# A change to a kernel

A Trainium2 kernel in raw Bass. Each change is traced through the code before it is run; then its result is given, and at the end why.

## The inputs

From the reference program:

~~~python
D_MODEL = 1024
BATCH = 1
SEQ = 512
DEPTH = 2
LRU_WIDTH = D_MODEL
LRU_BLOCKS = 8
LRU_BLOCK_W = LRU_WIDTH // LRU_BLOCKS
CONV_W = 4
LRU_C = 8.0
MLA_HEADS = 8
QK_NOPE = 128
QK_ROPE = 64
QK_HEAD = QK_NOPE + QK_ROPE
V_HEAD = D_MODEL // MLA_HEADS
Q_RANK = 256
KV_RANK = 128
ROPE_THETA = 10000.0
Q_BLOCK = 128
D_FF = -(-8 * D_MODEL // (3 * 256)) * 256
EPS = 1e-6
D_IN = LRU_WIDTH + Q_RANK + KV_RANK + QK_ROPE + 2 * D_MODEL
IN_SPLIT_POINTS = (LRU_WIDTH,
                   LRU_WIDTH + Q_RANK,
                   LRU_WIDTH + Q_RANK + KV_RANK,
                   LRU_WIDTH + Q_RANK + KV_RANK + QK_ROPE,
                   LRU_WIDTH + Q_RANK + KV_RANK + QK_ROPE + D_MODEL)
DEPTH_2 = 1
D_MIX = D_MODEL
MLSTM_WIDTH = D_MIX // 2
MLSTM_HEADS = 4
MLSTM_HEAD_DIM = MLSTM_WIDTH // MLSTM_HEADS
MLSTM_CHUNK = 64
CONV_WIDTH = 4
POOL_WIDTH = D_MIX - MLSTM_WIDTH
POOL_WINDOWS = (2, 4, 8, 16)
POOL_GROUPS = len(POOL_WINDOWS)
N_EXPERTS = 32
TOP_K = 4
def setup_inputs(seed=0):
    out = dict(first_inputs(seed))
    for name, value in second_inputs(seed + 1).items():
        if name != "x":
            out[name + "_2"] = value
    return out
def setup_inputs(seed=0):
    import zlib
    import numpy as np
    out = dict(_drawn_inputs(seed))
    spreads = {}
    factors = {'lru_ba': 8.0,
     'lru_bx': 4.388,
     'q_norm_g': 8.0,
     'kv_norm_g': 5.631,
     'ig_b_2': 64.0,
     'b_gate_2': 8.0,
     'b_up_2': 24.771,
     'b_down_2': 8.0,
     'head_norm_g_2': 2.855}
    for name, (base, spread) in spreads.items():
        noise = np.random.default_rng([zlib.crc32(name.encode()), seed]).standard_normal(out[name].shape)
        drawn = base * np.exp(spread * noise) if base else spread * noise
        out[name] = __import__('jax').numpy.asarray(drawn.astype(out[name].dtype))
    for name, factor in factors.items():
        out[name] = (out[name] * factor).astype(out[name].dtype)
    return out
~~~

## The kernel

This version passes the check below. Parts that the changes do not touch are left out, as marked.

~~~python
from contextlib import ExitStack
import numpy as np
import concourse.bass as bass
from concourse import mybir
F32 = mybir.dt.float32
F32R = mybir.dt.float32r
BF16 = mybir.dt.bfloat16
I32 = mybir.dt.int32
U32 = mybir.dt.uint32
ACT = mybir.ActivationFunctionType
ALU = mybir.AluOpType
AX = mybir.AxisListType
P = 128
D = 1024
S = 512
KD = D // P
NT = S // P
DEPTH = 2
HEADS = 8
NOPE, ROPE = 128, 64
QR, KVR = 256, 128
DFF = 2816
NF = DFF // P // 2
C_Q = D
C_KV = D + QR
C_KR = C_KV + KVR
C_GA = C_KR + ROPE
C_GB = C_GA + D
# ... lines 29 to 35 stand in the diff
K_MASK, K_TRI, K_LT = 390, 518, 646
K_INV, K_I32, K_I48 = 774, 790, 822
K_I64 = 892
NK = 1020
RAW_SLOTS, W_SLOTS = 4, 3
ADA_CHUNKS = 6 * D // 256
SLOT = 2048
class Signals:
    def __init__(self, nc, ctx, names, at, tag=""):
        self.sem = {n: ctx.enter_context(nc.semaphore(n + tag)) for n in names.split()}
        self.count = {n: 0 for n in self.sem}
        self.at, self.known = at, dict(at)
    def inc(self, name, number=None, also=(), n=1):
        self.count[name] += n
        for key in [(name, number), *also]:
            self.at[key] = (name, self.count[name])
        return self.sem[name], n
    def event(self, name, number=None):
        sem, value = self.known[name, number] if self.known else (next(iter(self.sem)), 1)
        return self.sem[sem], value
    def last(self, name):
        return self.sem[name], self.count[name]
# ... lines 58 to 66 left out
    for half in range(2):
# ... lines 68 to 80 left out
        self.sg, self.l, self.chunks, self.prev, self.used, self.hi = sg, l, chunks, prev, used, hi
# ... lines 82 to 129 left out
def column_sums(pe, out, sq, one, first, last):
    for t in range(NT):
        ins = pe.matmul(out[:, t:t + 1], sq[:, t * P:(t + 1) * P], one[:, 0:1], start=first and t == 0, stop=last, skip_group_check=True)
    return ins
def spread(pe, out, cols, ident):
    for t in range(NT):
        ins = pe.matmul(out[:, t * P:(t + 1) * P], cols[:, t:t + 1].broadcast_to([P, P]), ident, start=True, stop=True)
    return ins
def log1p(v, sg, sem, out, u, s, p):
    v.tensor_scalar(s, u, 2.0, None, ALU.add).then_inc(*sg.inc(sem))
    v.wait_ge(*sg.last(sem))
    v.reciprocal(s, s).then_inc(*sg.inc(sem))
# ... lines 142 to 151 left out
        v.tensor_scalar(out, out, 1.0 / n, None, ALU.add).then_inc(*sg.inc(sem))
        v.wait_ge(*sg.last(sem))
    v.scalar_tensor_tensor(out, out, 2.0, s, ALU.mult, ALU.mult).then_inc(*sg.inc(sem))
# ... lines 155 to 161 stand in the diff
        sp.wait_ge(*L.prev.sg.event("vec_used"))
    sp.dma_start(m["vec"][:], W["vecs"][l]).then_inc(*sg.inc("vec_in", n=16))
    by_k = lambda name: W[name][l].rearrange("(k p) n -> p k n", p=P)
# ... lines 165 to 169 left out
    for n, (kind, i, _) in enumerate(L.chunks):
# ... lines 171 to 173 left out
        if n == 4:
            if L.prev:
                sp.wait_ge(*L.prev.sg.event("acc", FIRST_GROUP["fo", 2 * KD - 1]))
# ... lines 177 to 194 left out
        elif kind == "uq":
            parts = []
            for k in range(2):
                dst = raw[:, k * 1024:(k + 1) * 1024].rearrange("p (h n) -> p h n", h=4)
                src = w_uq[:, k, 4 * i:4 * i + 4, :]
# ... lines 200 to 209 left out
        else:
            half, j = divmod(i, KD)
            parts = [(raw[:, 0:NF * P].rearrange("p (k n) -> p k n", k=NF),
                      w_fo[:, half * NF:(half + 1) * NF, j * P:(j + 1) * P])]
        for dst, src in parts:
            sp.dma_start(dst, src).then_inc(*sg.inc(f"raw_in{slot}", also=[("raw", n)], n=16))
# ... lines 216 to 220 left out
SCALE = (NOPE + ROPE) ** -0.5
def layer_act(act, L, after, start, m, b):
    K, X, HH, sg = m["K"], m["X"], m["HH"], L.sg
    fed = [AHEAD if L.prev else 0]
# ... lines 225 to 227 left out
            fed[0] += 1
    def square(t, k):
# ... lines 230 to 235 stand in the diff
        elif L.prev:
            act.wait_ge(*L.prev.sg.event("stat", 2))
        else:
            act.wait_ge(*start.event("st_stat", KD - 1))
        out, sums = (m["rc"], b[4][:, 0:NT]) if t or L.prev else (m["rstd"], b[4][:])
        act.activation(out[:], sums, ACT.Sqrt, bias=K[:, eps:eps + 1], scale=1.0 / D).then_inc(*sg.inc("act_root", t))
        scale, shift = (8, 0) if t == 0 else (32, 24)
        act.wait_ge(*sg.event("ada_out", t))
        for k in range(KD):
            if t == 0 and not L.prev and k in (0, 4):
                feed(k // 4)
            act.wait_ge(*sg.event("dve_h", ("n", t, k)))
            if k >= 2:
                act.wait_ge(*sg.event("hl", (t, k - 2)))
            h = dict(scale=m["mod"][:, scale + k:scale + k + 1], bias=m["mod"][:, shift + k:shift + k + 1])
            act.activation(m["nh"][:, k % 2, :], m["nt"][:, k % 2, :], ACT.Identity, **h)
            act.activation(HH[:, k, :], m["nt"][:, k % 2, :], ACT.Identity, **h).then_inc(*sg.inc("act_hi", ("h", t, k)))
    norm(0, K_E6)
    act.wait_ge(*sg.event("absa"))
    act.activation(m["sm"][:, 8:16], m["sm"][:, 0:8], ACT.Exp, scale=-1.0).then_inc(*sg.inc("act_out", "expa"))
# ... lines 256 to 333 left out
    for h in range(-2, HEADS):
        if 0 <= h + 1 < HEADS:
            for q in Q_ORDER:
# ... lines 337 to 340 left out
                act.activation(m["P2"][:, (h + 1) % 2, P_AT[q]:P_AT[q] + w], score_bank(b, q), ACT.Exp,
                                       bias=m["nm"][:, n % 8:n % 8 + 1], scale=SCALE,
# ... lines 343 to 370 left out
    for q in range(2 * NF):
        half, j = divmod(q, NF)
# ... lines 373 to 392 left out
def layer_dve(v, L, after, start, m, b):
    f = lambda t: t.bitcast(F32)
    K, X, HH, HL, vec, mod, sg = m["K"], m["X"], m["HH"], m["HL"], m["vec"], m["mod"], L.sg
# ... lines 396 to 429 left out
    def norm(t):
        v.wait_ge(*sg.event("act_root", t))
        if t or L.prev:
            root = b[4]
            v.reciprocal(m["rc"][:], m["rc"][:]).then_inc(*sg.inc("dve_out", ("rc", t), also=[("rc", t)]))
            v.wait_ge(*sg.event("spread", t))
        else:
            root = m["rstd"]
# ... lines 438 to 448 left out
                v.tensor_tensor(HL[:, k - 1, :], m["nh"][:, (k - 1) % 2, :], f(HH)[:, k - 1, :],
                                ALU.subtract).then_inc(*sg.inc("dve_lo", ("h", t, k - 1), also=[("hl", (t, k - 1))]))
# ... lines 451 to 458 left out
    sm, hb = m["sm"], m["hb"]
# ... lines 460 to 553 left out
    for h in range(-2, HEADS):
        if 0 <= h + 1 < HEADS:
            for q in Q_ORDER:
                n = 4 * (h + 1) + q
                one = lambda t: m[t][:, n % 8:n % 8 + 1]
# ... lines 559 to 561 left out
                v.tensor_reduce(one("mx"), score_bank(b, q), AX.X, ALU.max).then_inc(*sg.inc("step_dve"))
                v.wait_ge(*sg.last("step_dve"))
                v.tensor_scalar(one("nm"), one("mx"), -SCALE, None, ALU.mult).then_inc(*sg.inc("dve_max", n, also=[("max", n)] + [("max", n - 2)] * (q == 2)))
        if h + 2 < HEADS:
# ... lines 566 to 569 left out
            v.tensor_tensor(m["qa"][:, a % 2, :], b[4][:], m["T"][:], ALU.mult).then_inc(*sg.inc("dve_qa", a, also=[("qa", a)]))
        if 0 <= h + 1 < HEADS:
            for q in Q_ORDER:
                n, w = 4 * (h + 1) + q, (q + 1) * P
                one = lambda t: m[t][:, n % 8:n % 8 + 1]
                v.wait_ge(*sg.event("act_exp", n))
                v.reciprocal(one("rec"), one("sum")).then_inc(*sg.inc("step_dve"))
                v.wait_ge(*sg.last("step_dve"))
                pp = m["P2"][:, (h + 1) % 2, P_AT[q]:P_AT[q] + w]
                v.tensor_scalar(pp, pp, one("rec"), None, ALU.mult).then_inc(*sg.inc("dve_p", n, also=[("p", n)]))
        if h >= 0:
            for kb in (2, 3):
# ... lines 582 to 585 left out
                v.tensor_copy(m["PT"][:, T_AT[kb]:T_AT[kb] + w], b[5 + kb % 2][:, 0:w]).then_inc(*sg.inc("dve_pt", (h, kb), also=[("pt", (h, kb))]))
# ... lines 587 to 589 left out
                feed(W_INDEX["out", h - 6])
            v.wait_ge(*sg.event("o", h))
            v.scalar_tensor_tensor(m["to"][:], m["tgb"][:, h, :], 1.0, b[7][:], ALU.add, ALU.mult).then_inc(*sg.inc("step_dve"))
# ... lines 593 to 598 stand in the diff
            k = (i * count + j) % KD
            v.wait_ge(*sg.event("acc", g + j))
            v.scalar_tensor_tensor(X[:, k, :], b[(g + j) % 4][:], mod[:, gain + k:gain + k + 1], X[:, k, :],
                                           ALU.mult, ALU.add).then_inc(*sg.inc("dve_free", g + j, also=[("free", g + j), *also]))
# ... lines 603 to 608 stand in the diff
    norm(1)
    for q in range(2 * NF):
        half, j = divmod(q, NF)
# ... lines 612 to 623 left out
        v.tensor_tensor(m["hidl"][:, j, :], fh, f(m["hidh"])[:, j, :], ALU.subtract).then_inc(*sg.inc("dve_lo", ("ff", q), also=[("ffl", q)]))
        if j == NF - 1:
            if half == 0 and not L.prev:
                v.wait_ge(*sg.event("ada_col", 15))
                modulate(b[7], 40, 48, ("vec_used", None))
            for jj in range(KD):
                feed(W_INDEX["fo", half * KD + jj] + 2)
                if half:
                    v.wait_ge(*sg.event("dve_free", FIRST_GROUP["fo", jj]))
                if half and jj == KD - 1:
# ... lines 634 to 639 stand in the diff
    one = K[:, K_ONE:K_ONE + P]
    def bank(g):
        if g >= 4:
            pe.wait_ge(*sg.event("free", g - 4))
        elif L.prev:
            pe.wait_ge(*L.prev.sg.event("free", GROUPS + g - 4))
        return b[g % 4]
# ... lines 647 to 657 stand in the diff
    def ada_columns(kind, i):
        r = L.ada_after.get((kind, i))
        if r is None:
# ... lines 661 to 665 left out
        for j in range(2):
            c = 2 * chunk + j
            ins = pe.matmul(b[7 if which == "own" else 6][:, c:c + 1], m["acc"][:, r % 2, j * P:(j + 1) * P], one[:, 0:1], start=True, stop=True)
        ins.then_inc(*sg.inc("pe_step", also=[("ada_col", r)]))
    def dense(kind, i, xh=HH, xl=HL, norm=None):
        n, g = W_INDEX[kind, i], FIRST_GROUP[kind, i]
        hi, lo = weights(n)
        for j in range(2):
            out = bank(g + j)
            for k in range(KD):
                c = k * 256 + j * P
                if norm is not None and j == 0:
                    pe.wait_ge(*sg.event("hl", (norm, k)))
                ins = split3(pe, out[:], hi[:, c:c + P], lo[:, c:c + P], xh[:, k, :], xl[:, k, :], k == 0, k == KD - 1)
            ins.then_inc(*sg.inc("pe_step", also=[("acc", g + j), *([("w_used", n)] if j else [])]))
# ... lines 681 to 716 left out
        ins = split3(pe, out[:], m["ckvh"][:, tok], m["ckvl"][:, tok], ukv_hi[:, c:c + 512], ukv_lo[:, c:c + 512], True, True)
# ... lines 718 to 723 left out
    for h in range(-2, HEADS):
# ... lines 725 to 737 left out
        if h + 2 < HEADS:
# ... lines 739 to 751 left out
            ins.then_inc(*sg.inc("pe_step", also=[("qr_acc", a)]))
# ... lines 753 to 755 left out
            ins.then_inc(*sg.inc("pe_step", also=[("kn_acc", a), *([("w_used", W_INDEX["uq", 0])] if a == 3 else []), *([("w_used", W_INDEX["uq", 1]), ("w_used", W_INDEX["ukv", 0])] if a == 7 else [])]))
        if h >= 0:
            for kb in range(4):
# ... lines 759 to 763 left out
                for q in range(kb, 4):
                    pe.wait_ge(*sg.event("p", 4 * h + q))
                    c = P_AT[q] + kb * P
                    ins = pe.transpose(b[5 + kb % 2][:, (q - kb) * P:(q - kb + 1) * P], m["P2"][:, h % 2, c:c + P], K[:, K_ID:K_ID + P])
                ins.then_inc(*sg.inc("pe_step", also=[("t", (h, kb))]))
# ... lines 769 to 774 left out
                                start=(kb == 0), stop=(kb == 3))
            ins.then_inc(*sg.inc("pe_step", also=[("o", h)]))
# ... lines 777 to 785 stand in the diff
            dense("fi", half * NF + j, norm=None if half or j else 1)
        for j in range(KD):
            i = half * KD + j
# ... lines 789 to 791 left out
            pe.wait_ge(*sg.event("ffl", half * NF + NF - 1))
            for k in range(NF):
                c = k * P
# ... lines 795 to 803 stand in the diff
    K = m["K"]
    if who == "sp":
        engine.dma_start(K[:], W["consts"][:, 0:K_KEPT]).then_inc(*sg.inc("st_k", n=16))
        engine.dma_start(m["mask0"][:], W["consts"][:, K_MASK:K_MASK + P]).then_inc(*sg.inc("st_k", n=16))
# ... lines 808 to 814 left out
    if who == "dve":
# ... lines 816 to 819 left out
        v.tensor_copy(m["idb"][:], K[:, K_ID:K_ID + P])
# ... lines 821 to 841 left out
        for t in range(0, 8):
            engine.wait_ge(*sg.event("st_xt", t))
            dst = m["X"][:, t, :]
# ... lines 845 to 897 left out
def tensors(nc, ctx):
    m = {}
    def at(name, kib, shape, dtype=F32):
        m[name] = nc.alloc_sbuf_tensor_at(name, [shape[0], *shape[1:]], dtype, offset=BASE + int(kib * KB))
# ... lines 902 to 939 left out
    at("fth", 172, [P, 2, S])
    at("fh", 176, [P, 2, S])
# ... lines 942 to 947 stand in the diff
    at("ang", 180, [P, S])
    at("rot", 182, [P, S])
# ... lines 950 to 955 left out
    o = up(int(202.125 * KB) + K_KEPT * 4)
    mix_tensors(at, o)
# ... lines 958 to 966 stand in the diff
BASE = 16512
def program(nc, W, at):
    with ExitStack() as ctx:
# ... lines 970 to 973 left out
        for l in range(DEPTH):
            sg = Signals(nc, ctx, LAYER_SIGNALS, at.setdefault(f"layer{l}", {}), f"_{l}")
            layers.append(Part(sg, l, layer_chunks(l), layers[-1] if l else None, "raw_used", "w_hi"))
        mix = Signals(nc, ctx, MIX_SIGNALS, at.setdefault("mix", {}))
        mixed = Part(mix, DEPTH, [(*c, True) for c in MIX_CHUNKS], layers[-1], "mix_used", "mix_hi")
# ... lines 979 to 982 left out
        W = dict(W, h2tok=nc.dram_tensor("h2_by_token", (S, D), F32).ap(),
                 ybuf=nc.dram_tensor("expert_results", ((MAXB + 1) * BLK, D), F32).ap(),
                 terms=nc.dram_tensor("bias_terms", (3, 96, D), BF16).ap())
# ... lines 986 to 995 left out
        def blocks(eng, who):
            eng.wait_ge(*route.event("bei"))
            return eng.value_load(m["bei"][0:1, NB:NB + 1], min_val=1, max_val=MAXB)
        def zero_results(pool, first, count):
            with pool.Fori(0, count) as i:
                rows = W["ybuf"][bass.ds((first + i) * BLK, BLK), :].rearrange("t (h n d) -> (t h) n d", h=2, d=P)
                zero = m["zero"][:].rearrange("p (o d) -> p o d", o=1).broadcast_to([P, NT, P])
# ... lines 1003 to 1043 left out
def constants():
    K = np.zeros((P, NK), np.float32)
    i = np.arange(P)
    K[:, K_ID:K_ID + P] = np.eye(P)
# ... lines 1048 to 1050 left out
    half = ROPE // 2
    K[:, K_INVF] = (np.float64(10000.0) ** (-(np.arange(half) * 2) / ROPE)).astype(np.float32)[i % half]
    K[:, K_SG] = np.where((i >= 64) & (i < 96), -1.0, 1.0)
    K[:, K_PH] = np.where(i < 64, np.pi / 2, 0.0)
    K[:, K_TRI:K_TRI + P] = i[None, :] >= i[:, None]
# ... lines 1056 to 1060 left out
    K[:, K_E6], K[:, K_E5] = 1e-6, 1e-5
    return K
def columns(v):
# ... lines 1064 to 1070 stand in the diff
    for at, name in ((V2_FIN, "final_norm_g"), (V2_N1, "norm1_g_2"), (V2_CW, "conv_w_2"), (V2_HN, "head_norm_g_2"),
                     (V2_PS, "pool_scale_2"), (V2_N2, "norm2_g_2")):
        c = columns(i[name])
        v[:, at:at + c.shape[1]] = c
# ... lines 1075 to 1078 left out
    v[:, V2_PM] = p % EXPERTS
# ... lines 1080 to 1085 left out
EXPERTS, TOP = 32, 4
BLK = 64
MAXB = S * TOP // BLK + EXPERTS
MIN_BLOCKS = S * TOP // BLK
V2_FIN, V2_N1, V2_CW, V2_HN, V2_PS, V2_N2, V2_IG, V2_FG, V2_TOK, V2_PM, V2_HALF = 0, 8, 16, 48, 52, 56, 64, 65, 66, 70, 71
NV2 = 72
# ... lines 1092 to 1094 left out
BESIDE_AT = {x: n for n, x in enumerate(sum(BESIDE, []))}
# ... lines 1096 to 1098 left out
def mix_groups():
    first, g = {}, 0
    for c in MIX_CHUNKS:
        first[c] = g
# ... lines 1103 to 1109 stand in the diff
    f = lambda t: t.bitcast(F32)
    K, X, HH, HL, vec = m["K"], m["X"], m["HH"], m["HL"], m["vec2"]
    one = K[:, K_ONE:K_ONE + P]
    CC = len(MIX_CHUNKS)
    if who == "sp":
        sp = engine
        w_in, w_out = [W[n][0].rearrange("(k p) n -> p k n", p=P) for n in ("w_in_2", "w_out_2")]
# ... lines 1117 to 1123 stand in the diff
                sp.wait_ge(*sg.event("pre", 7))
                sp.dma_start(m["pw"][:], W["pool_w_2"][0].rearrange("g c d -> c g d")).then_inc(*sg.inc("mix_small", "pw", n=16))
                sp.dma_start(m["wr"][:], W["w_router_2"][0].rearrange("(k p) e -> p k e", p=P)).then_inc(*sg.inc("mix_router", n=16))
                sp.dma_start(m["brow"][:], W["b_router_2"].broadcast_to([P, EXPERTS])).then_inc(*sg.inc("mix_router", also=[("router", None)], n=16))
            for e in L.raw_free(n):
                sp.wait_ge(*e)
            src = w_out[:, :, i * 256:(i + 1) * 256] if kind == "out" else \
                w_in[:, :, MIX_COLUMN[kind] + i * 256:MIX_COLUMN[kind] + i * 256 + 256]
            sp.dma_start(m["RAW"][:, L.raw(n), :].rearrange("p (k n) -> p k n", k=KD), src).then_inc(*sg.inc(f"mix_raw{L.raw(n)}", also=[("raw", n)], n=16))
        return
    if who == "pool":
        pool = engine
        pool.wait_ge(*sg.event("hl", KD - 1))
        for i, name in enumerate(("b_gate_2", "b_up_2", "b_down_2")):
            pool.dma_start(m["bf"][:, i, :], W[name][0].rearrange("e (q n) -> (e q) n", q=4)).then_inc(*sg.inc("mix_bias", also=[("bias", None)], n=16))
        pool.wait_ge(*sg.event("bias"))
        for j in range(3):
# ... lines 1141 to 1144 left out
            if j < 2:
                pool.tensor_tensor(m["bf"][:], m["bf"][:], m["bt"][:, j], ALU.subtract).then_inc(*sg.inc("mix_split", also=[("rest", j)]))
# ... lines 1147 to 1149 left out
    if who == "act":
        act = engine
        fed = [AHEAD]
        def feed(upto):
# ... lines 1154 to 1171 stand in the diff
        tanh_n = 0
        for n, (kind, i) in enumerate(MIX_CHUNKS):
            feed(n + 2)
            g = MIX_FIRST[kind, i]
            if kind == "qk":
                for j in range(2):
# ... lines 1178 to 1180 left out
                    act.activation(m["xpad"][:, j, 3:3 + S], b[(g + j) % 4][:], ACT.Copy).then_inc(*sg.inc("mix_free_act", also=[("free", g + j)]))
                for j in range(2):
# ... lines 1183 to 1185 left out
                    act.activation(m["stm"][:, j, :], m["qk"][:, 2 * i + j, :], ACT.Tanh, scale=0.5).then_inc(*sg.inc("mix_out_act", also=[("qkt", 2 * i + j)]))
            elif kind == "v":
                for j in range(4):
                    act.wait_ge(*sg.event("acc", g + j))
                    act.activation(m["v2"][:, j, 2 * i:2 * i + 2, 0:MD], b[(g + j) % 4][:, 0:256].rearrange("p (h c) -> p h c", h=2), ACT.Copy).then_inc(*sg.inc("mix_free_act", also=[("free", g + j)]))
                if i == 0:
                    act.wait_ge(*sg.event("row_abs"))
                    act.activation(m["row"][0:4, 2, :], m["row"][0:4, 1, :], ACT.Exp, scale=-1.0).then_inc(*sg.inc("mix_out_act", also=[("row_exp", None)]))
                else:
                    act.wait_ge(*sg.event("row_m"))
                    act.activation(m["row"][0:4, 2, :], m["row"][0:4, 1, :], ACT.Exp, scale=-1.0).then_inc(*sg.inc("mix_out_act", also=[("row_em", None)]))
# ... lines 1197 to 1236 left out
        act.activation(m["rs16"][:], m["vv"][:], ACT.Sqrt, bias=K[:, K_E5:K_E5 + 1]).then_inc(*sg.inc("mix_out_act", also=[("rs_root", None)]))
        act.wait_ge(*sg.event("rs"))
        for h in range(MH):
# ... lines 1240 to 1242 left out
            ins.then_inc(*sg.inc("mix_out_act", also=[("hn_act", h)]))
        for h in range(MH):
            act.wait_ge(*sg.event("ym", h))
            act.activation(HH[:, h, :], m["hm"][:, h, :], ACT.Copy).then_inc(*sg.inc("mix_out_act", also=[("ymh", h)]))
        def square(k):
            act.wait_ge(*sg.event("x2", k))
            if k >= 2:
                act.wait_ge(*sg.event("rsq_used", k - 2))
            act.activation(m["sq"][:, k % 2, :], X[:, k, :], ACT.Square).then_inc(*sg.inc("mix_out_act", also=[("rsq", k)]))
# ... lines 1252 to 1258 left out
    if who == "dve":
        v = engine
        fed = [AHEAD]
        def feed(upto):
# ... lines 1263 to 1292 stand in the diff
            g = MIX_FIRST[kind, i]
            if kind == "gate":
                v.wait_ge(*sg.event("acc", g))
                v.tensor_scalar(row(0), b[g % 4][0:4, :], vec[0:4, V2_IG:V2_IG + 1], None, ALU.add).then_inc(*sg.inc("mix_free_dve", also=[("free", g)]))
                v.wait_ge(*sg.event("acc", g + 1))
                v.tensor_scalar(row(5), b[(g + 1) % 4][0:4, :], vec[0:4, V2_FG:V2_FG + 1], None, ALU.add).then_inc(*sg.inc("mix_free_dve", also=[("free", g + 1)]))
                v.wait_ge(*sg.event("free", g + 1))
                v.tensor_scalar(row(3), row(5), -1.0, None, ALU.mult).then_inc(*sg.inc("mix_dve"))
                v.wait_ge(*sg.last("mix_dve"))
                v.tensor_tensor(row(1), row(5), row(3), ALU.max).then_inc(*sg.inc("mix_out_dve", also=[("row_abs", None)]))
            elif kind == "qk":
                for j in range(2):
                    blk = 2 * i + j
                    pre, pad = m["qk"][:, blk, :], m["xpad"][:, j, :]
                    cw = lambda t: vec[:, V2_CW + 8 * t + blk:V2_CW + 8 * t + blk + 1]
                    v.wait_ge(*sg.event("free", g + j))
                    v.tensor_scalar(pre, pad[:, 0:S], cw(0), None, ALU.mult).then_inc(*sg.inc("mix_dve"))
                    v.wait_ge(*sg.last("mix_dve"))
                    v.scalar_tensor_tensor(pre, pad[:, 1:1 + S], cw(1), pre, ALU.mult, ALU.add).then_inc(*sg.inc("mix_dve"))
                    v.wait_ge(*sg.last("mix_dve"))
                    v.scalar_tensor_tensor(pre, pad[:, 2:2 + S], cw(2), pre, ALU.mult, ALU.add).then_inc(*sg.inc("mix_dve"))
                    v.wait_ge(*sg.last("mix_dve"))
                    v.scalar_tensor_tensor(pre, pad[:, 3:3 + S], cw(3), pre, ALU.mult, ALU.add).then_inc(*sg.inc("mix_out_dve", also=[("pre", blk)]))
                for j in range(2):
                    blk = 2 * i + j
                    v.wait_ge(*sg.event("qkt", blk))
                    v.scalar_tensor_tensor(m["qk"][:, blk, :], m["stm"][:, j, :], 1.0, m["qk"][:, blk, :], ALU.add, ALU.mult).then_inc(*sg.inc("mix_out_dve", also=[("qk_done", blk)]))
# ... lines 1320 to 1322 left out
                v.tensor_scalar(row(3), row(3), 0.0, None, ALU.max).then_inc(*sg.inc("mix_dve"))
                v.wait_ge(*sg.last("mix_dve"))
                v.tensor_tensor(row(3), row(3), row(1), ALU.add).then_inc(*sg.inc("mix_dve"))
                v.wait_ge(*sg.last("mix_dve"))
                v.tensor_scalar(row(3), row(3), -1.0, None, ALU.mult).then_inc(*sg.inc("mix_dve"))
# ... lines 1328 to 1330 left out
                v.tensor_tensor_scan(row(4), row(6), row(3), 0.0, ALU.mult, ALU.add).then_inc(*sg.inc("mix_dve"))
                v.wait_ge(*sg.last("mix_dve"))
                v.tensor_tensor(row(0), row(0), row(4), ALU.subtract).then_inc(*sg.inc("mix_dve"))
                v.wait_ge(*sg.last("mix_dve"))
                v.tensor_tensor_scan(row(5), row(0), row(0), 0.0, ALU.max, ALU.max).then_inc(*sg.inc("mix_dve"))
                v.wait_ge(*sg.last("mix_dve"))
                v.tensor_tensor(row(1), row(4), row(5), ALU.add).then_inc(*sg.inc("mix_out_dve", also=[("row_m", None)]))
# ... lines 1338 to 1348 left out
                v.tensor_copy(m["gcol"][:], b[5][:, 0:32]).then_inc(*sg.inc("mix_out_dve", also=[("gcol", None)]))
# ... lines 1350 to 1358 left out
        def pooled(gi):
            v.wait_ge(*sg.event("emptied", ("u", gi)))
            u = src = m["upad"][:, gi % 2, :]
            for d in range(gi + 1):
                to = m["spad"][:, d % 2, :]
                v.tensor_tensor(to[:, 16:16 + S], src[:, 16:16 + S], src[:, 16 - (1 << d):16 - (1 << d) + S], ALU.add).then_inc(*sg.inc("mix_dve"))
                v.wait_ge(*sg.last("mix_dve"))
                src = to
# ... lines 1367 to 1371 left out
            v.tensor_tensor(pl[:, 0:w], src[:, 16:16 + w], m["inv"][:, 0:w], ALU.mult).then_inc(*sg.inc("mix_dve"))
            v.wait_ge(*sg.last("mix_dve"))
            v.tensor_tensor(pl[:, 0:w], pl[:, 0:w], u[:, 16:16 + w], ALU.subtract).then_inc(*sg.inc("mix_out_dve", also=[("pooled", gi)]))
# ... lines 1375 to 1380 left out
                v.tensor_tensor(m["dnc"][:, two], den, m["gcol"][:, 16 + 8 * half + h:16 + 8 * half + h + 5:4], ALU.max).then_inc(*sg.inc("mix_dve"))
# ... lines 1382 to 1388 left out
                ins = v.scalar_tensor_tensor(m["dnc"][:, two], den, -1.0, m["dnc"][:, two], ALU.mult, ALU.max)
# ... lines 1390 to 1399 left out
            v.tensor_tensor(m["vv"][:, c], m["mv"][:, c, 1], m["dnc"][:, c], ALU.mult).then_inc(*sg.inc("mix_dve"))
            v.wait_ge(*sg.last("mix_dve"))
            v.tensor_tensor(m["vv"][:, c], m["vv"][:, c], m["dnc"][:, c], ALU.mult).then_inc(*sg.inc("mix_out_dve", also=[("spreads", None)]))
# ... lines 1403 to 1412 left out
        for j in range(3):
            v.wait_ge(*sg.event("yph", j))
            v.tensor_tensor(HL[:, 4 + j, :], m["yp"][:, j, :], f(HH)[:, 4 + j, :], ALU.subtract).then_inc(*sg.inc("mix_out_dve", also=[("ypl", j)]))
        centred(MH - 1)
        v.wait_ge(*sg.event("yph", 3))
        v.tensor_tensor(HL[:, 7, :], m["yp"][:, 3, :], f(HH)[:, 7, :], ALU.subtract).then_inc(*sg.inc("mix_out_dve", also=[("ypl", 3)]))
        v.wait_ge(*sg.event("rs_root"))
        v.reciprocal(m["rs16"][:], m["rs16"][:]).then_inc(*sg.inc("mix_out_dve", also=[("rs", None)]))
        v.wait_ge(*sg.event("rs"))
        for h in range(MH):
            for q in (0, 1):
                hc = m["hc"][:, h, q * P:(q + 1) * P]
                ins = v.tensor_scalar(hc, hc, m["rs16"][:, 4 * h + q:4 * h + q + 1], None, ALU.mult)
            ins.then_inc(*sg.inc("mix_out_dve", also=[("hn_dve", h)]))
        for h in range(MH + 1):
            if h < MH:
                v.wait_ge(*sg.event("turned", h))
                v.wait_ge(*sg.event("tho", h))
                v.tensor_tensor(m["hm"][:, h, :], b[4 + h][:], m["tho"][:, h, :], ALU.mult).then_inc(*sg.inc("mix_out_dve", also=[("ym", h)]))
# ... lines 1432 to 1437 stand in the diff
                k = 2 * i + j
# ... lines 1439 to 1454 stand in the diff
                pe.wait_ge(*sg.event("free", g - 4))
            else:
                pe.wait_ge(*L.prev.sg.event("free", GROUPS + g - 4))
            return b[g % 4]
        def scored(k):
# ... lines 1460 to 1469 stand in the diff
            return m["WHI"][:, L.w(n), :], m["WLO"][:, L.w(n), :]
        for kind, i in MIX_CHUNKS[:MIX_AT["u", 0]]:
            n, g = MIX_AT[kind, i], MIX_FIRST[kind, i]
            hi, lo = weights(kind, i)
            for j in range(MIX_GROUPS[kind]):
                o = bank(g + j)
                for k in range(KD):
                    if kind == "v":
                        tok = slice(j * P, (j + 1) * P)
                        ins = split3(pe, o[:, 0:256], HH[:, k, tok], HL[:, k, tok], hi[:, k * 256:(k + 1) * 256],
                                     lo[:, k * 256:(k + 1) * 256], k == 0, k == KD - 1)
                    else:
                        c = k * 256 + j * (4 if kind == "gate" else P)
                        if n == 0 and j == 0:
                            pe.wait_ge(*sg.event("hl", k))
                        ins = split3(pe, o[:], hi[:, c:c + P], lo[:, c:c + P], HH[:, k, :], HL[:, k, :], k == 0, k == KD - 1)
                ins.then_inc(*sg.inc("mix_pe", also=[("acc", g + j), *([("w_used", n)] if j == MIX_GROUPS[kind] - 1 else [])]))
        ident = K[:, K_ID:K_ID + P]
# ... lines 1488 to 1491 left out
        ins.then_inc(*sg.inc("mix_pe", also=[("gcol_t", None)]))
# ... lines 1493 to 1553 left out
        def out_part(k, half):
# ... lines 1555 to 1562 left out
            for j in range(4):
                d = 4 + j if half == 0 else j
                pe.wait_ge(*sg.event("yml" if half else "ypl", j))
                c = d * 256 + (k % 2) * P
                ins = split3(pe, b[k % 4][:], hi[:, c:c + P], lo[:, c:c + P], HH[:, d, :], HL[:, d, :], d == 4, d == 3)
            if half:
                ins.then_inc(*sg.inc("mix_pe", also=[("out", k), *([("w_used", MIX_AT["out", k // 2])] if k % 2 else [])]))
        def turn(h):
# ... lines 1571 to 1574 left out
            ins.then_inc(*sg.inc("mix_pe", also=[("turned", h)]))
# ... lines 1576 to 1584 left out
        for k in range(KD):
            if k >= 4:
                out_part(k, 0)
            out_part(k, 1)
            if k >= 3:
# ... lines 1590 to 1595 stand in the diff
    at("qk", 128, [P, KD, S])
    at("hm", 128, [P, MH, S])
    at("v2", 144, [P, NT, MH, V_COL])
# ... lines 1599 to 1607 left out
    at("spad", 191.25, [P, 2, S + 16])
    at("bf", 186.25, [P, 3, 256])
    at("bt", 189.25, [P, 3, 3, 256], BF16)
# ... lines 1611 to 1617 stand in the diff
        for n in shape[1:]:
            size *= n
# ... lines 1620 to 1630 left out
class LoopSignals(Signals):
    def total(self, sem):
        return self.known.get(("total", sem), ("", 1))[1]
    def value(self, name, number=None):
        return self.known.get((name, number), ("", 1))[1]
# ... lines 1636 to 1638 left out
    def event(self, name, number=None, loop=None, back=0):
        if not self.known:
            return self.sem["mo_pe"], loop + 1
        sem, value = self.known[name, number]
        total = self.total(sem)
        return self.sem[sem], loop * total + (value + total * ((sem in MOE_SEEDED) - back))
def route_program(engine, who, sg, m, b, W, mo, mix):
    K, X, vec = m["K"], m["X"], m["vec2"]
    one = K[:, K_ONE:K_ONE + P]
    ident = K[:, K_ID:K_ID + P]
    if who == "sp":
        sp = engine
        sp.wait_ge(*mix.event("out", KD - 1))
        for dst, src in ((m["lt"][:], W["consts"][:, K_LT:K_LT + P]), (m["i32"][:], W["consts"][:, K_I32:K_I32 + EXPERTS]),
                         (m["i48"][:], W["consts"][:, K_I48:K_I48 + NB + 1]), (m["i64"][:], W["consts"][:, K_I64:K_I64 + P])):
# ... lines 1654 to 1663 left out
    if who == "act":
# ... lines 1665 to 1670 left out
        for g in range(8):
            t, half = g // 2, slice((g % 2) * 512, (g % 2 + 1) * 512)
# ... lines 1673 to 1679 left out
        for t in range(NT):
            ins = act.activation(m["gates"][:, 4 * t:4 * t + 4], m["mxm"][:, 8 * t:8 * t + 4], ACT.Exp,
                                 bias=m["nmx"][:, t:t + 1], accum_out=m["gs"][:, t:t + 1])
        ins.then_inc(*sg.inc("ro_act", "gexp", also=[("gexp", None)]))
        act.drain().then_inc(mo.sem["mo_act"], mo.total("mo_act"))
    if who == "dve":
        v = engine
        L, mx, mi = m["L"], m["mxm"], m["mi"]
# ... lines 1688 to 1859 left out
                sp.wait_ge(*sg.event("used", c, loop=i, back=1)).then_inc(sg.sem[f"mo_raw{c}"], 16)
# ... lines 1861 to 1871 left out
            sp.wait_ge(*sg.event("used", c, loop=count, back=1)).then_inc(sg.sem[f"mo_raw{c}"], 16)
# ... lines 1873 to 1897 left out
def moe_dve(v, sg, m, b, count):
    gc, uc, th, hh = m["gc"][:], m["uc"][:], m["th"][:], m["hh"][:]
# ... lines 1900 to 1915 left out
def moe_pe(pe, sg, m, b, count):
# ... lines 1917 to 1919 left out
    def bias(out, sel, w):
# ... lines 1921 to 1969 left out
    turn(b[6], m["hh"]).then_inc(sg.sem["mo_last"], 1)
# ... lines 1971 to 1976 left out
        ins = products(c, b[2], m["hT"])
# ... lines 1978 to 2073 left out
    at = {}
    for _ in range(2):
        nc = _bacc.Bacc("TRN2", target_bir_lowering=False, num_devices=1)
        W = {n: nc.dram_tensor(n, a.shape, mybir.dt.from_np(a.dtype), kind="ExternalInput").ap() for n, a in arrays.items()}
# ... lines 2078 to 2081 left out
~~~

## The check

Each version is built for the chip and then run in the instruction-level simulator with its race detector on. The run must end, and the outputs must be finite and agree with the reference within bounds. A version can fail by a data race, a semaphore race, a deadlock, NaN or inf, wrong values, a read of memory that it has not written, or a refusal by the build. The simulator fills memory that was never written with NaN and refuses most reads of bytes that still belong to an earlier tile.

## Change 1, to the kernel above

~~~diff
--- before.py
+++ after.py
@@ -29,7 +29,7 @@
 KB = 1024
 LRU_C = 8.0
 V_BADA, V_CW, V_CB, V_BA, V_BX, V_AP, V_QG, V_KVG = 0, 48, 80, 88, 96, 104, 112, 114
-NVEC = 115
+V_FIN, NVEC = 115, 123
 K_ID, K_J2, K_ONE = 0, 128, 256
 K_INVF, K_SG, K_PH, K_E6, K_E5, K_MOD = 384, 385, 386, 387, 388, 389
 K_KEPT = 390
@@ -155,7 +155,7 @@
     v.wait_ge(*sg.last(sem))
 LAYER_SIGNALS = """step_act step_dve raw_in0 raw_in1 raw_in2 raw_in3 vec_in lruw_in raw_used w_hi pe_step
     act_free dve_free act_out dve_out act_sq act_root act_hi dve_h dve_lo act_exp act_pt act_qk
-    dve_max dve_p dve_qa dve_pt dve_y ada_out"""
+    dve_max dve_p dve_qa dve_pt dve_y dve_sum ada_out"""
 def layer_loads(sp, L, start, m, W):
     sg, l = L.sg, L.l
     if L.prev:
@@ -230,6 +230,10 @@
         if (t, k) >= (1, 2):
             act.wait_ge(*sg.event("sq_used", (t, k - 2) if k >= 2 else (t - 1, KD - 2 + k)))
         act.activation(m["sq"][:, k % 2, :], X[:, k, :], ACT.Square).then_inc(*sg.inc("act_sq", (t, k)))
+        if t == 2 and L.l == DEPTH - 1:
+            if k >= 2:
+                act.wait_ge(*sg.event("sqg_used", k - 2))
+            act.activation(m["sqg"][:, k % 2, :], X[:, k, :], ACT.Square, scale=m["vec"][:, V_FIN + k:V_FIN + k + 1]).then_inc(*sg.inc("act_sq", ("g", k)))
     def norm(t, eps):
         if t:
             act.wait_ge(*sg.event("stat", t))
@@ -593,6 +597,21 @@
             v.wait_ge(*sg.last("step_dve"))
             v.tensor_tensor(m["ya"][:, h, :], m["ya"][:, h, :], m["to"][:], ALU.add).then_inc(*sg.inc("dve_y", h, also=[("y", h)]))
     low_y(HEADS - 1)
+    def add_square(t, k):
+        if not 0 < k < KD - 1:
+            return
+        sets = [("sq", "sums", t, "sq_used", lambda n: (t, n), (t, k))]
+        if t == 2 and L.l == DEPTH - 1:
+            sets.append(("sqg", "sumg", "g", "sqg_used", lambda n: n, ("g", k)))
+        for src, dst, key, used, number, squared in sets:
+            v.wait_ge(*sg.event("act_sq", squared))
+            if k > 1:
+                v.wait_ge(*sg.event("summed", (key, k - 1)))
+            elif t == 2 and key == 2:
+                v.wait_ge(*sg.event("stat", 1))
+            before = m[src][:, 0, :] if k == 1 else m[dst][:]
+            v.tensor_tensor(m[dst][:], before, m[src][:, k % 2, :], ALU.add).then_inc(
+                *sg.inc("dve_sum", also=[("summed", (key, k)), (used, number(k)), *([(used, number(0))] if k == 1 else [])]))
     def residual(kind, i, count, gain, also=()):
         g = FIRST_GROUP[kind, i]
         for j in range(count):
@@ -603,6 +622,8 @@
     for i in range(4):
         feed(W_INDEX["out", i] + 2)
         residual("out", i, 2, 16, [("x", None)])
+        for k in (2 * i - 1, 2 * i):
+            add_square(1, k)
     if not L.prev:
         v.wait_ge(*sg.event("ada_col", 11))
         modulate(b[7], 34, 40, ("ada_out", 1))
@@ -634,6 +655,8 @@
                     for n in range(AHEAD):
                         low(v, m, after, n)
                 residual("fo", half * KD + jj, 1, 40)
+                if half:
+                    add_square(2, jj - 1)
     v.wait_ge(*sg.event("dve_free", FIRST_GROUP["fo", 2 * KD - 1]))
 def layer_pe(pe, L, m, b):
     K, HH, HL, sg = m["K"], m["HH"], m["HL"], L.sg
@@ -647,11 +670,21 @@
     def weights(n):
         pe.wait_ge(*sg.event("w", n))
         return m["WHI"][:, L.w(n), :], m["WLO"][:, L.w(n), :]
-    def stat(t, blocks):
-        for k in blocks:
-            pe.wait_ge(*sg.event("act_sq", (t, k)))
-            ins = column_sums(pe, b[4], m["sq"][:, k % 2, :], one, k == 0, k == KD - 1)
-            ins.then_inc(*sg.inc("pe_step", also=[("sq_used", (t, k)), *([("stat", t)] if k == KD - 1 else [])]))
+    def stat(t):
+        k = KD - 1
+        both = t == 2 and L.l == DEPTH - 1
+        pe.wait_ge(*sg.event("summed", (t, k - 1)))
+        column_sums(pe, b[4][:, 0:NT], m["sums"], one, True, False)
+        if both:
+            pe.wait_ge(*sg.event("summed", ("g", k - 1)))
+            column_sums(pe, b[4][:, NT:2 * NT], m["sumg"], one, False, False)
+        pe.wait_ge(*sg.event("act_sq", (t, k)))
+        ins = column_sums(pe, b[4][:, 0:NT], m["sq"][:, k % 2, :], one, False, True)
+        if both:
+            ins.then_inc(*sg.inc("pe_step", also=[("sums", t)]))
+            pe.wait_ge(*sg.event("act_sq", ("g", k)))
+            ins = column_sums(pe, b[4][:, NT:2 * NT], m["sqg"][:, k % 2, :], one, False, True)
+        ins.then_inc(*sg.inc("pe_step", also=[("sq_used", (t, k)), ("stat", t)]))
     def root(t):
         pe.wait_ge(*sg.event("rc", t))
         spread(pe, b[4], m["rc"], K[:, K_ID:K_ID + P]).then_inc(*sg.inc("pe_step", also=[("spread", t)]))
@@ -777,9 +810,7 @@
     pe.wait_ge(*sg.event("yl", KD - 1))
     for i in range(4):
         dense("out", i, m["yh"], m["yl"])
-        if i:
-            stat(1, (2 * i - 2, 2 * i - 1))
-    stat(1, (KD - 2, KD - 1))
+    stat(1)
     root(1)
     for half in range(2):
         for j in range(NF):
@@ -795,9 +826,7 @@
                 ins = split3(pe, out[:], hi[:, c:c + P], lo[:, c:c + P], m["hidh"][:, k, :], m["hidl"][:, k, :], k == 0, k == NF - 1)
             ins.then_inc(*sg.inc("pe_step", also=[("acc", g), ("w_used", n)]))
             ada_columns("fo", i)
-            if half and j >= 2:
-                stat(2, (j - 2,))
-    stat(2, (KD - 2, KD - 1))
+    stat(2)
 ADA_DVE = [i for i in range(FIRST_ADA) if i % 3]
 START_SIGNALS = "st_sq st_stat st_x st_k st_c st_pos st_dve st_xt st_ev st_sin st_eva st_ada " + " ".join(f"st_w{i}" for i in range(FIRST_ADA))
 def start_program(engine, who, sg, m, b, W):
@@ -942,6 +971,9 @@
     at("nt", 180, [P, 2, S])
     at("nh", 184, [P, 2, S])
     at("rstd", 188, [P, S])
+    at("sums", 188, [P, S])
+    at("sqg", 180, [P, 2, S])
+    at("sumg", 184, [P, S])
     at("sq", 190, [P, 2, S])
     at("posi", 176, [P, S], I32)
     at("posf", 178, [P, S])
@@ -958,9 +990,14 @@
     moe_tensors(at)
     for name, n, dt in (("vec", NVEC, F32), ("mod", 48, F32), ("acc", 512, F32), ("idb", P, BF16), ("maskb", P, BF16),
                         ("c", 8, F32), ("sm", 48, F32), ("hb", 32, F32), ("mx", 8, F32), ("nm", 8, F32),
-                        ("sum", 8, F32), ("rec", 8, F32), ("rc", 4, F32), ("warm", 1, F32), ("zero", P, F32)):
+                        ("sum", 8, F32), ("rec", 8, F32), ("rc", 4, F32), ("zero", P, F32)):
         shape = [P, 2, 256] if name == "acc" else [P, n]
         at(name, o / KB, shape, dt)
+        if name == "sm":
+            at("rc2", o / KB, [P, NT])
+            at("gsum", (o + 32) / KB, [P, NT])
+        if name == "mx":
+            at("warm", o / KB, [P, 1])
         o += up(n * (2 if dt == BF16 else 4))
     assert BASE + o <= 229368, o
     return m
@@ -1064,7 +1101,7 @@
     return np.ascontiguousarray(np.asarray(v).reshape(-1, P).T)
 def layer_vectors(i, l):
     parts = [i["b_ada"][l], i["conv_w"][l], i["conv_b"][l], i["lru_ba"][l], i["lru_bx"][l], i["lru_a_param"][l],
-             i["q_norm_g"][l], i["kv_norm_g"][l]]
+             i["q_norm_g"][l], i["kv_norm_g"][l], i["final_norm_g"]]
     return np.concatenate([columns(p) for p in parts], axis=1)
 def block_vectors(i):
     v = np.zeros((P, NV2), np.float32)
@@ -1103,7 +1140,7 @@
         g += MIX_GROUPS[c[0]]
     return first
 MIX_FIRST = mix_groups()
-MIX_SIGNALS = """mix_act mix_dve mix_pe mix_raw0 mix_raw1 mix_raw2 mix_raw3 mix_used mix_hi mix_small mix_free_act
+MIX_SIGNALS = """mix_act mix_dve mix_pe mix_raw0 mix_raw1 mix_raw2 mix_raw3 mix_used mix_hi mix_gain mix_small mix_free_act
     mix_free_dve mix_out_act mix_out_dve mix_router mix_bias mix_split mix_terms"""
 def mix_program(engine, who, L, m, b, W):
     sg = L.sg
@@ -1117,7 +1154,9 @@
         for n, (kind, i) in enumerate(MIX_CHUNKS):
             if n == RAW_SLOTS:
                 sp.wait_ge(*L.prev.sg.event("dve_free", FIRST_GROUP["fo", 2 * KD - 1]))
-                for dst, src in ((vec[:], W["vecs2"]), (m["tri"][:], W["consts"][:, K_TRI:K_TRI + P]),
+                sp.dma_start(vec[:], W["vecs2"]).then_inc(*sg.inc("mix_gain", also=[("gains", None)], n=16))
+                sp.wait_ge(*L.prev.sg.event("act_sq", ("g", KD - 1)))
+                for dst, src in ((m["tri"][:], W["consts"][:, K_TRI:K_TRI + P]),
                                  (m["inv"][:], W["consts"][:, K_INV:K_INV + 16])):
                     sp.dma_start(dst, src).then_inc(*sg.inc("mix_small", also=[("small", None)], n=16))
             if (kind, i) == ("u", 1):
@@ -1154,18 +1193,10 @@
             while fed[0] <= min(upto, CC - 1):
                 high(act, m, L, fed[0])
                 fed[0] += 1
-        for t in range(2):
-            if t:
-                for k in range(KD):
-                    act.wait_ge(*sg.event("x1", k))
-                    if k >= 2:
-                        act.wait_ge(*sg.event("sq_used", k - 2))
-                    act.activation(m["sq"][:, k % 2, :], X[:, k, :], ACT.Square).then_inc(*sg.inc("mix_out_act", also=[("sq", k)]))
-                act.wait_ge(*sg.event("stat"))
-            else:
-                act.wait_ge(*L.prev.sg.event("stat", 2))
-            e = K_E5 if t else K_E6
-            act.activation(m["rc"][:], b[4 + t][:, 0:NT], ACT.Sqrt, bias=K[:, e:e + 1], scale=1.0 / D).then_inc(*sg.inc("mix_out_act", also=[("root", t)]))
+        act.wait_ge(*L.prev.sg.event("sums", 2))
+        act.activation(m["rc"][:], b[4][:, 0:NT], ACT.Sqrt, bias=K[:, K_E6:K_E6 + 1], scale=1.0 / D).then_inc(*sg.inc("mix_out_act", also=[("root", 0)]))
+        act.wait_ge(*sg.event("gsum"))
+        act.activation(m["rc2"][:], m["gsum"][:], ACT.Sqrt, bias=K[:, K_E5:K_E5 + 1], scale=1.0 / D).then_inc(*sg.inc("mix_out_act", also=[("root", 1)]))
         for k in range(KD):
             act.wait_ge(*sg.event("h", k))
             act.activation(HH[:, k, :], m["nh"][:, k % 2, :], ACT.Copy).then_inc(*sg.inc("mix_out_act", also=[("hh", k)]))
@@ -1263,30 +1294,40 @@
             while fed[0] <= min(upto, CC - 1):
                 low(v, m, L, fed[0])
                 fed[0] += 1
-        v.wait_ge(*sg.event("small"))
+        v.wait_ge(*sg.event("gains"))
         v.tensor_scalar(vec[:, V2_HN:V2_HN + 4], vec[:, V2_HN:V2_HN + 4], 0.5, None, ALU.mult).then_inc(*sg.inc("mix_dve"))
         v.wait_ge(*sg.last("mix_dve"))
-        for t in range(2):
-            v.wait_ge(*sg.event("root", t))
-            v.reciprocal(m["rc"][:], m["rc"][:]).then_inc(*sg.inc("mix_out_dve", also=[("rc", t)]))
-            v.wait_ge(*sg.event("spread", t))
-            if t == 0:
-                for k in range(KD):
-                    v.scalar_tensor_tensor(X[:, k, :], X[:, k, :], vec[:, V2_FIN + k:V2_FIN + k + 1], b[4][:],
-                                           ALU.mult, ALU.mult).then_inc(*sg.inc("mix_out_dve", also=[("x1", k)]))
-                continue
-            for k in range(KD + 1):
-                if k < KD:
-                    if k >= 2:
-                        v.wait_ge(*sg.event("hh", k - 2))
-                        v.wait_ge(*sg.event("hl", k - 2))
-                    v.scalar_tensor_tensor(m["nh"][:, k % 2, :], X[:, k, :], vec[:, V2_N1 + k:V2_N1 + k + 1], b[5][:],
-                                           ALU.mult, ALU.mult).then_inc(*sg.inc("mix_out_dve", also=[("h", k)]))
-                if k:
-                    v.wait_ge(*sg.event("h", k - 1))
-                    v.wait_ge(*sg.event("hh", k - 1))
-                    v.tensor_tensor(HL[:, k - 1, :], m["nh"][:, (k - 1) % 2, :], f(HH)[:, k - 1, :],
-                                    ALU.subtract).then_inc(*sg.inc("mix_out_dve", also=[("hl", k - 1)]))
+        v.tensor_tensor(m["gg"][:], vec[:, V2_FIN:V2_FIN + KD], vec[:, V2_N1:V2_N1 + KD], ALU.mult).then_inc(*sg.inc("mix_dve"))
+        v.wait_ge(*sg.last("mix_dve"))
+        v.wait_ge(*sg.event("root", 0))
+        v.reciprocal(m["rc"][:], m["rc"][:]).then_inc(*sg.inc("mix_out_dve", also=[("rc", 0)]))
+        v.wait_ge(*L.prev.sg.event("stat", 2))
+        v.wait_ge(*sg.event("rc", 0))
+        v.tensor_tensor(m["gsum"][:], b[4][:, NT:2 * NT], m["rc"][:], ALU.mult).then_inc(*sg.inc("mix_dve"))
+        v.wait_ge(*sg.last("mix_dve"))
+        v.tensor_tensor(m["gsum"][:], m["gsum"][:], m["rc"][:], ALU.mult).then_inc(*sg.inc("mix_out_dve", also=[("gsum", None)]))
+        v.wait_ge(*sg.event("root", 1))
+        v.reciprocal(m["rc2"][:], m["rc2"][:]).then_inc(*sg.inc("mix_dve"))
+        v.wait_ge(*sg.last("mix_dve"))
+        v.tensor_tensor(m["rc2"][:], m["rc2"][:], m["rc"][:], ALU.mult).then_inc(*sg.inc("mix_out_dve", also=[("rc", 1)]))
+        v.wait_ge(*sg.event("spread", 1))
+        for k in range(KD + 1):
+            if k < KD:
+                if k >= 2:
+                    v.wait_ge(*sg.event("hh", k - 2))
+                    v.wait_ge(*sg.event("hl", k - 2))
+                v.scalar_tensor_tensor(m["nh"][:, k % 2, :], X[:, k, :], m["gg"][:, k:k + 1], b[5][:],
+                                       ALU.mult, ALU.mult).then_inc(*sg.inc("mix_out_dve", also=[("h", k)]))
+            if k:
+                v.wait_ge(*sg.event("h", k - 1))
+                v.wait_ge(*sg.event("hh", k - 1))
+                v.tensor_tensor(HL[:, k - 1, :], m["nh"][:, (k - 1) % 2, :], f(HH)[:, k - 1, :],
+                                ALU.subtract).then_inc(*sg.inc("mix_out_dve", also=[("hl", k - 1)]))
+        v.wait_ge(*sg.event("spread", 0))
+        for k in range(KD):
+            v.scalar_tensor_tensor(X[:, k, :], X[:, k, :], vec[:, V2_FIN + k:V2_FIN + k + 1], b[4][:],
+                                   ALU.mult, ALU.mult).then_inc(*sg.inc("mix_out_dve", also=[("x1", k)]))
+        v.wait_ge(*sg.event("small"))
         row = lambda r: m["row"][0:4, r, :]
         for n, (kind, i) in enumerate(MIX_CHUNKS):
             feed(n + 2)
@@ -1432,6 +1473,13 @@
             if h:
                 v.wait_ge(*sg.event("ymh", h - 1))
                 v.tensor_tensor(HL[:, h - 1, :], m["hm"][:, h - 1, :], f(HH)[:, h - 1, :], ALU.subtract).then_inc(*sg.inc("mix_out_dve", also=[("yml", h - 1)]))
+        def add_square(k):
+            v.wait_ge(*sg.event("rsq", k))
+            if k > 1:
+                v.wait_ge(*sg.event("summed", k - 1))
+            before = m["sq"][:, 0, :] if k == 1 else m["sums"][:]
+            v.tensor_tensor(m["sums"][:], before, m["sq"][:, k % 2, :], ALU.add).then_inc(
+                *sg.inc("mix_out_dve", also=[("summed", k), ("rsq_used", k), *([("rsq_used", 0)] if k == 1 else [])]))
         for i in range(4):
             feed(MIX_AT["out", i] + 2)
             for j in range(2):
@@ -1439,16 +1487,15 @@
                 v.wait_ge(*sg.event("out", k))
                 v.wait_ge(*sg.event("x1", k))
                 v.tensor_tensor(X[:, k, :], X[:, k, :], b[k % 4][:], ALU.add).then_inc(*sg.inc("mix_free_dve", also=[("x2", k)]))
+                if k >= 2:
+                    add_square(k - 1)
     if who == "pe":
         pe = engine
         def root(t):
             pe.wait_ge(*sg.event("rc", t))
-            spread(pe, b[4 + t], m["rc"], K[:, K_ID:K_ID + P]).then_inc(*sg.inc("mix_pe", also=[("spread", t)]))
+            spread(pe, b[4 + t], m["rc2" if t else "rc"], K[:, K_ID:K_ID + P]).then_inc(*sg.inc("mix_pe", also=[("spread", t)]))
+        pe.wait_ge(*sg.event("gsum"))
         root(0)
-        for k in range(KD):
-            pe.wait_ge(*sg.event("sq", k))
-            ins = column_sums(pe, b[5], m["sq"][:, k % 2, :], one, k == 0, k == KD - 1)
-            ins.then_inc(*sg.inc("mix_pe", also=[("sq_used", k), *([("stat", None)] if k == KD - 1 else [])]))
         root(1)
         def bank(g):
             if g >= 4:
@@ -1460,10 +1507,10 @@
             pe.wait_ge(*sg.event("x2", k))
             for t in range(NT):
                 pe.matmul(b[4 + t][:, 0:EXPERTS], X[:, k, t * P:(t + 1) * P], m["wr"][:, k, :], start=(k == 0), stop=(k == KD - 1), skip_group_check=True)
-            pe.wait_ge(*sg.event("rsq", k))
+        def squares(of, last):
             for t in range(NT):
-                ins = pe.matmul(b[4 + t][:, EXPERTS:EXPERTS + 1], m["sq"][:, k % 2, t * P:(t + 1) * P], one[:, 0:1], start=False, stop=(k == KD - 1), skip_group_check=True)
-            ins.then_inc(*sg.inc("mix_pe", also=[("rsq_used", k), *([("logits", None)] if k == KD - 1 else [])]))
+                ins = pe.matmul(b[4 + t][:, EXPERTS:EXPERTS + 1], of[:, t * P:(t + 1) * P], one[:, 0:1], start=False, stop=last, skip_group_check=True)
+            return ins
         def weights(kind, i):
             n = MIX_AT[kind, i]
             pe.wait_ge(*sg.event("w", n))
@@ -1590,6 +1637,10 @@
                 scored(k - 3)
         for k in range(KD - 3, KD):
             scored(k)
+        pe.wait_ge(*sg.event("summed", KD - 2))
+        squares(m["sums"], False)
+        pe.wait_ge(*sg.event("rsq", KD - 1))
+        squares(m["sq"][:, (KD - 1) % 2, :], True).then_inc(*sg.inc("mix_pe", also=[("logits", None)]))
 def score_place(b, s):
     return [b[4][:], b[5][:, 0:3 * P], b[4][:, 0:2 * P], b[5][:, 3 * P:S]][s]
 def mix_tensors(at, tail):
@@ -1611,7 +1662,7 @@
     at("pw", 195.375, [P, 4, P])
     at("pl", 198.125, [P, 2, S])
     o = tail
-    for name, shape in (("vec2", [P, NV2]), ("tri", [P, P]), ("inv", [P, 16]), ("gcol", [P, 32]), ("st6", [P, 4, 6]), ("mv", [P, 16, 2]), ("dnc", [P, 16]), ("vv", [P, 16]), ("rs16", [P, 16]),
+    for name, shape in (("vec2", [P, NV2]), ("gg", [P, KD]), ("tri", [P, P]), ("inv", [P, 16]), ("gcol", [P, 32]), ("st6", [P, 4, 6]), ("mv", [P, 16, 2]), ("dnc", [P, 16]), ("vv", [P, 16]), ("rs16", [P, 16]),
                         ("wr", [P, KD, EXPERTS]), ("brow", [P, EXPERTS])):
         at(name, o / KB, shape)
         size = 4
~~~

### Trace

1. The diff, in order.
   - `vec` grows from 115 to 123 columns (`V_FIN`), and semaphore `dve_sum` is added.
   - ACT `square` at t == 2 in the last layer also writes `sqg`, scaled by `vec[:, V_FIN+k]`.
   - DVE gains `add_square`, which adds squares into `sums` and `sumg`, with calls after the `out` and `fo` residuals.
   - PE `stat` now does two or four small column sums into bank 4, columns 0:4 and 4:8, with a new event `("sums", t)`. The interleaved `stat` calls go.
   - `sums` is at 188, `sqg` at 180, `sumg` at 184. `rc2` and `gsum` lie over `sm`, and `warm` over `mx`.
   - `layer_vectors` gains `final_norm_g`. `mix_gain` is added and the SP loads are split.
   - The mix norms are fused: ACT roots, DVE `gg`, `gsum` and `rc2`, PE `root`. X is scaled later.
   - The router's squares are summed on DVE. `gg` is put into the mix tail.

2. Is the new vector column block filled? `parts` ends with `final_norm_g`. 1024 values become `[128, 8]`, giving columns 115..122, and `W["vecs"][l]` feeds `m["vec"][:]` of 123 columns. The shapes agree. In layer 1 the load follows layer 0's `vec_used`, and ACT's t == 2 squares come far behind DVE work that uses the layer's vectors.

3. Does `add_square(1, k)` cover the right blocks? i = 0 gives k = -1, 0, both returned. i = 1 gives 1, 2; i = 2 gives 3, 4; i = 3 gives 5, 6. For t == 2, `jj - 1` with jj = 0..7 gives 1..6 accepted. k = 1 adds slots 0 and 1 and posts `sq_used` for 0 and 1. k = 2 reads slot 0, refilled after `sq_used (t, 0)`. PE takes k = 7 from slot 1. Every block counts once.

4. Can ACT and DVE block each other here? `square(1,2)` needs `sq_used (1,0)`, posted by `add_square(1,1)` at i = 1, directly before `add_square(1,2)` asks for `act_sq (1,2)`. At t == 2, `square(2,7)` needs `add_square(2,5)`, issued at jj = 6, ahead of the `low(v, m, after, n)` calls at jj = 7. `sqg` follows the same pace through `sqg_used`. No cycle shows in the printed lines; the ACT loop calling `square` is left out.

5. Is `sums` overwritten too early? At t == 2, k == 1, DVE waits `stat 1`, which PE posts after reading `sums`. Layer 1's first write stands behind norm(0), whose root waits layer 0's `stat 2`. In layer 0 the address is `rstd`, read by DVE in norm(0), before the new writes. `sqg` and `sumg` reuse `nt` and `nh`, whose uses in norm(1) are over by the second `fo` half. These close.

6. Are the bank 4 accumulation bits right with two groups? First matmul: `start=first and t == 0` on column 0. The Trainium skill (PSUM) states that such a matmul clears the bits of the whole 2 KiB bank on the quadrants written, without clearing data. Columns 1..3 and then 4..7 come with start False and clear bits, so they overwrite. The closing column sums add onto set bits. No later `start` occurs until `root(0)`. Values are right.

7. Who may read bank 4, and when? In the last layer `stat(2)` issues, after the closing sum on columns 0:4, `ins.then_inc(*sg.inc("pe_step", also=[("sums", t)]))`. It then waits `act_sq ("g", 7)` and issues four more matmuls into `b[4][:, NT:2 * NT]`, then `stat`. Meanwhile mix ACT does `act.wait_ge(*L.prev.sg.event("sums", 2))` and reads `b[4][:, 0:NT]` with Sqrt.

8. Does anything order that Sqrt with the last four matmuls? ACT waits only for `sums`, earlier in PE's stream. PE waits only for `act_sq ("g", 7)`, earlier in ACT's stream: it is posted by the `sqg` square, after which ACT reaches the Sqrt. Neither engine waits for the other's later instruction. With `sqg` block 7 squared right after `sq` block 7, PE's wait is typically met soon, so the writes to columns 4..7 fall at about the time of the read.

9. Do disjoint columns make it safe? The outputs cover all 128 partitions, so all four quadrants of bank 4 are shared. The Trainium skill (PSUM) says two engines in the same bank and quadrant at once raise `PSUM_COLLISION` even on disjoint columns, TensorE writes against ScalarE reads included, and that guarding must be by bank and quadrant, not by address. The kernel elsewhere appears to take care: `("max", n - 2)` is re-posted at q == 2. The suspicion stands.

10. DVE's read `b[4][:, NT:2 * NT]` waits `stat 2` and follows `root 0`, so ACT's read is over. PE's `root(0)` waits `gsum`, so the spread into bank 4 comes after both reads. These accesses are closed.

11. Do the aliased tails clash? If `mix_tensors(at, o)` and the later list start at the same `o`, `vec2` takes columns 0..71, `gg` 72..79, and `tri` begins at 80, over `V_FIN`. SP loads `vec2` after the last `dve_free`, and `tri` only after `act_sq ("g", 7)`. `V_FIN` survives until read. `gsum` and `rc2` lie in `sm`, eight floats apart and four long, so they do not meet. The uses of `warm` are left out.

12. Is the algebra right? With r the first reciprocal root, the mean square of x·r·g is r²·Σ(g·x)²/1024. `gsum` multiplies by `rc` twice; `rc2` becomes the second reciprocal times `rc`; `gg` holds both gains. `h` uses the unscaled X, and X is scaled by `V2_FIN` and bank 4 afterwards on the same engine. Finite and correct.

13. Router: `scored` starts columns 0:32 at k == 0, and column 32 is added later without start onto clear bits. `add_square(k - 1)` runs for k = 2..7, covering 1..6, and PE adds block 7. `logits` is posted by the last matmul, so readers come after both groups.

14. Weighing: the unordered pair in bank 4, PE writes to columns 4..7 against ACT's Sqrt read of columns 0..3, exists on every schedule because no wait links them. The other new accesses traced have closing waits. The forecast is a PSUM bank conflict reported as a data race at the hand-over from the last layer to the mix block. The remaining doubt is whether the detector judges by bank or only by bytes.

Verdict before the run: it fails with a data race (chance of passing: 17 in 100).

### Result

The version failed with a data race.

~~~text
PsumBankConflict: PSUM bank conflict (core 0): Activation READ(bank4) and the earlier PE WRITE(bank4) both use PSUM bank 4, partitions 0-31, and nothing orders them: the earlier instruction is PE instruction #5870 and engine Activation is only synchronized with PE instructions through #5866.
Prior Instruction I-13655 :  PE Matmult out=[dt.float32@bank4_set+7:[[512, 128], [1, 1]]] in=[dt.float32@K_104_set+256:[[390, 128], [1, 1]], dt.float32@sqg_93_set+896:[[1024, 128], [1, 128]]] start_tensor_calc=False stop_tensor_calc=True tile_size=(128, 128) tile_position=(0, 0)  update:S[pe_step_1]++1
Current Instruction I-2538 : ACT Activation wait:S[pe_step_1]>=210 out=[dt.float32@rc_209_set:[[4, 128], [1, 4]]] in=[dt.float32@bank4_set:[[512, 128], [1, 4]], dt.float32@K_104_set+387:[[390, 128], [1, 1]], 0.0009765625, 0] func=ActivationFunctionType.Sqrt  update:S[mix_out_act]++1
~~~

## Trying a fix

Steps 7 to 9 found this fault: ACT's Sqrt waits `pe_step_1>=210`, the `("sums", 2)` count on PE #5866, while PE #5870, the closing `sqg` matmul into `bank4_set+7`, stays unordered. A repair can hold the bank 4 read until `("stat", 2)`, which #5870 posts.

~~~diff
--- before.py
+++ after.py
@@ -1194,5 +1194,5 @@
                 high(act, m, L, fed[0])
                 fed[0] += 1
-        act.wait_ge(*L.prev.sg.event("sums", 2))
+        act.wait_ge(*L.prev.sg.event("stat", 2))
         act.activation(m["rc"][:], b[4][:, 0:NT], ACT.Sqrt, bias=K[:, K_E6:K_E6 + 1], scale=1.0 / D).then_inc(*sg.inc("mix_out_act", also=[("root", 0)]))
         act.wait_ge(*sg.event("gsum"))
~~~

`("stat", 2)` is posted by PE's last matmul into columns 4 to 7, so the Sqrt follows every bank 4 write of `stat(2)`. PE needs only `act_sq ("g", 7)`, which ACT posts earlier, so no cycle arises. `root(0)` still waits for `gsum`, behind both reads. Semaphore counts and memory are unchanged. The main risk is a second fault hidden so far, such as an aliased tensor or the later scaling of `X` against left-out lines. Chance of passing: 85 in 100.

The patched version passed the check.

The run confirms that waiting for `("stat", 2)` orders the Sqrt after every `stat(2)` write to bank 4 and brings up no second fault in the simulator; the patched version was not run on a chip. The patch cures the fault with just that order. It gives up the overlap of ACT's Sqrt with the last four matmuls, and no printed line waits for `("sums", 2)` any more. Another place to mend is PE's `stat`, giving the `sumg` and `sqg` sums a bank of their own, with `first` true in the `sumg` call and DVE's read moved to that bank; the printed lines do not show which bank is free there.

## Why change 1 failed

The rule comes from the message and from the Trainium skill's PSUM page: two engines must be ordered by bank and quadrant, not by address. Before the change, ACT's first Sqrt of the mix block waited for `L.prev.sg.event("stat", 2)`, which the last matmul of `stat` posted, so no write of that sum was left to meet the read.

A chip can be harmed (not run): the PSUM page measured a TensorE write against a ScalarE read as `PSUM_COLLISION`, status 1004, with mostly wrong data for the reader, in runs whose two streams overlapped in time.

The trace in hindsight. The forecast was right. Steps 7 to 9 decided it, and they hold. The result settles the doubt in step 14, whether the detector judges "by bank or only by bytes": disjoint columns were enough. Step 4 rests on the left-out loop that calls `square`, and the "If" of step 11 is settled by printed lines: `mix_tensors(at, o)` sets `o = tail`, and only `moe_tensors(at)` stands between that call and the later list, so both start at the same `o`; the size step inside `mix_tensors` is left out. The patched version keeps both parts and passed, so no deadlock or clash showed there.

To carry over. When a change posts an event partway through a sequence of matmuls so that another engine may read early, check that every later matmul of that sequence into the same PSUM bank and quadrants, even in other columns, is ordered before or after that read.
